# A change to a kernel

A Trainium2 kernel in raw Bass. Each change is traced through the code before it is run; then its result is given, and at the end why.

## The inputs

From the reference program:

~~~python
D_MODEL = 2048
BATCH = 1
SEQ = 256
DEPTH = 2
D_CONV = 512
D_HGRN = 768
D_RET = 768
D_MIX = D_CONV + D_HGRN + D_RET
CONV_WIDTH = 31
HGRN_HEAD_DIM = 128
HGRN_HEADS = D_HGRN // HGRN_HEAD_DIM
RET_HEAD_DIM = 128
RET_HEADS = D_RET // RET_HEAD_DIM
CHUNK = 64
D_FF = 4 * D_MODEL
ROPE_BASE = 10000.0
LN_EPS = 1e-5
DEEPNORM_ALPHA = (2.0 * DEPTH) ** 0.25
DEEPNORM_BETA = (8.0 * DEPTH) ** -0.25
SPLITS = (D_CONV, D_CONV,
          D_HGRN, D_HGRN, D_HGRN, D_HGRN,
          D_RET, D_RET, D_RET, D_RET)
D_IN = sum(SPLITS)
HEAD_DIM = 128
GRID_W = 64
NA_HEADS = 6
NA_WIN_H = 8
NA_WIN_W = 16
DN_HEADS = 6
DN_CONV = 5
DN_CHUNK = 64
MEM_HEADS = 4
MEM_LEN = 256
DIFF_HEADS = 6
DIFF_VDIM = 2 * HEAD_DIM
Q_BLOCK = 128
ROPE_THETA = 10000.0
EPS = 1e-6
N_EVEN = (DEPTH + 1) // 2
N_ODD = DEPTH // 2
NA_W = NA_HEADS * HEAD_DIM
DN_W = DN_HEADS * HEAD_DIM
MEM_W = MEM_HEADS * HEAD_DIM
DIFF_W = DIFF_HEADS * DIFF_VDIM
MIX_W = NA_W + DN_W + MEM_W
def setup_inputs(seed=0):
    out = dict(first_inputs(seed))
    for name, value in second_inputs(seed + 1).items():
        if name != "x":
            out[name + "_2"] = value
    return out
def setup_inputs(seed=0):
    import zlib
    import numpy as np
    out = dict(_drawn_inputs(seed))
    spreads = {}
    factors = {'b_dw': 5.812,
     'conv_ln_g': 8.0,
     'conv_ln_b': 8.0,
     'hgrn_lb': 8.0,
     'hgrn_norm_g': 8.0,
     'ret_gn_g': 8.0,
     'ret_gn_b': 8.0,
     'mem_norm_g_2': 8.0,
     'na_q_norm_2': 8.0,
     'na_k_norm_2': 8.0,
     'na_rpb_2': 8.0,
     'dn_dt_bias_2': 8.0,
     'dn_out_norm_2': 3.271,
     'e_mem_q_norm_2': 8.0,
     'e_mem_k_norm_2': 8.0,
     'df_q_norm_2': 7.211,
     'df_k_norm_2': 8.0,
     'df_subln_2': 12.714,
     'o_mem_q_norm_2': 8.0,
     'o_mem_k_norm_2': 8.0}
    for name, (base, spread) in spreads.items():
        noise = np.random.default_rng([zlib.crc32(name.encode()), seed]).standard_normal(out[name].shape)
        drawn = base * np.exp(spread * noise) if base else spread * noise
        out[name] = __import__('jax').numpy.asarray(drawn.astype(out[name].dtype))
    for name, factor in factors.items():
        out[name] = (out[name] * factor).astype(out[name].dtype)
    return out
~~~

## The kernel

This version passes the check below. Parts that the changes do not touch are left out, as marked.

~~~python
import math
import numpy as np
import concourse.bass as bass
from concourse import mybir
F32 = mybir.dt.float32
F32R = mybir.dt.float32r
I32 = mybir.dt.int32
ACT = mybir.ActivationFunctionType
ALU = mybir.AluOpType
AX_X = mybir.AxisListType.X
P = 128
SEQ = 256
TT = SEQ // P
D = 2048
KT = D // P
NC = 512
# ... lines 17 to 24 left out
D_IN = 2 * CONV_C + 8 * HW
# ... lines 26 to 28 left out
BLOCKS = 8
KB = KT // BLOCKS
AHEAD = 6
# ... lines 32 to 79 left out
def set_up(nc, dram, out):
    k = Core()
    k.nc, k.dram, k.out = nc, dram, out
    k.at = {}
    def sb(name, address, shape, dtype=F32):
        size = 4 * int(np.prod(shape[1:]))
        return nc.alloc_sbuf_tensor_at("sb_" + name, shape, dtype, offset=base + address)
    def small(name, shape, dtype=F32):
        at = k.small
# ... lines 89 to 91 left out
    k.sb, k.sb_small = sb, small
    K = 1024
# ... lines 94 to 100 left out
    k.scratch = 80 * K
    k.p0 = 112 * K
# ... lines 103 to 110 stand in the diff
    k.small, k.small_end = t0 + 2 * K, t0 + 4 * K
    k.stats = small("stats", [P, TT, D // NC, 6])
# ... lines 113 to 127 left out
    k.ps_unit = nc.alloc_psum_tensor("ps_unit", [P, 2, TT, NC], F32)
    k.ps = nc.alloc_psum_tensor("ps_mix", [P, 4, NC], F32)
    def count(*names):
        return (Count(nc.alloc_semaphore(name)) for name in names)
# ... lines 132 to 136 left out
    k.raw_ready = [nc.alloc_semaphore(f"raw_ready{j}") for j in range(BLOCKS)]
    k.hi_ready = nc.alloc_semaphore("hi_ready")
    k.lo_ready = nc.alloc_semaphore("lo_ready")
# ... lines 140 to 147 stand in the diff
    k.stats_units = 0
    k.consts_in, k.row_in, k.eps_set, k.turn_source = count("consts_in", "row_in", "eps_set", "turn_source")
    k.x_in = [Count(nc.alloc_semaphore(f"x_in{c}")) for c in range(D // NC)]
# ... lines 151 to 155 left out
def sp_units(sp, k, weights, units, column=0):
    first = k.block0["sp"]
    k.block0["sp"] += units * BLOCKS
    with sp.Fori(0, units // 2) as i:
        for s in range(2):
            sp_unit(sp, k, weights, 0, i * (2 * BLOCKS) + first, s, i * (2 * NC) + (column + s * NC))
def sp_first_units(sp, k, x, weights):
    w = weights.rearrange("(kt p) n -> p kt n", p=P)
    for c in range(CONV_UNITS * BLOCKS):
        j, at = c % BLOCKS, c // BLOCKS * NC
        if c % 2 == 0 and c // 2 < D // NC:
            cols = slice(c // 2 * NC, (c // 2 + 1) * NC)
# ... lines 168 to 170 left out
    k.block0["sp"] += CONV_UNITS * BLOCKS
def sp_even_out(sp, k, weights):
    first = k.block0["sp"]
    k.block0["sp"] += OUT_UNITS * BLOCKS
    w = weights.rearrange("(kt p) n -> p kt n", p=P)
    for c in range(OUT_UNITS * BLOCKS):
        j, at = c % BLOCKS, c // BLOCKS * NC
        kt = KB * j
# ... lines 179 to 186 left out
def act_split(act, k, b0, c):
    j = c % BLOCKS
    act.wait_ge(k.raw_ready[j], b0 * 2 + 16 * (c // BLOCKS + 1))
    k.nc.scalar.activation(k.w_hi[:, j], k.raw[:, j], ACT.Copy).then_inc(k.hi_ready, 1)
def dve_split(dve, k, b0, c):
    j = c % BLOCKS
    dve.wait_ge(k.hi_ready, b0 + (c + 1))
    k.nc.vector.tensor_tensor(k.w_lo[:, j], k.raw[:, j], k.w_hi[:, j].bitcast(F32), ALU.subtract).then_inc(k.lo_ready, 1)
def pe_block(pe, k, b0, c, hi, lo, tiles=range(TT)):
    s, j = c // BLOCKS % 2, c % BLOCKS
    if 0 in tiles:
        if j == 0:
            pe.wait_ge(k.evacuated, b0 + (c + BLOCKS))
        pe.wait_ge(k.lo_ready, b0 + (c + 1))
    for n in range(KB):
        kt = KB * j + n
        for t in tiles:
            tokens = slice(t * P, (t + 1) * P)
            acc = k.ps_unit[:, s, t, :]
# ... lines 206 to 214 left out
def seam_bank(k, n):
    t, c = SEAM_BANKS[n]
    part = slice(4 * c, 4 * c + 4), slice(t * P, (t + 1) * P)
    return k.ps[:, n % 4, :].rearrange("p (a s) -> p a s", a=4), k.a_hi[:, part[0], part[1]], k.a_lo[:, part[0], part[1]]
def pe_seam_bank(pe, k, tile, n):
    t, c = SEAM_BANKS[n]
    pe.wait_ge(*k.turn_source.next("pe"))
    if n >= 4:
        pe.wait_ge(*k.turn_lo.next("pe bank"))
    for x in range(4):
        last = k.nc.tensor.transpose(k.ps[:, n % 4, x * P:(x + 1) * P], tile(4 * c + x, t), k.ident)
# ... lines 226 to 231 left out
        last = pe_block(pe, k, b0, c0 + j, hi, lo, (0,))
# ... lines 233 to 254 left out
def act_seam_bank(act, k, n):
    bank, hi, _ = seam_bank(k, n)
    act.wait_ge(*k.turned.next("act"))
    k.nc.scalar.activation(hi, bank, ACT.Copy).then_inc(*k.turn_hi.up())
# ... lines 259 to 269 left out
def dve_seam_bank(dve, k, n):
    bank, hi, lo = seam_bank(k, n)
    dve.wait_ge(*k.turn_hi.next("dve"))
    k.nc.vector.tensor_tensor(lo, bank, hi.bitcast(F32), ALU.subtract).then_inc(*k.turn_lo.up())
def dve_seam(dve, k, b0, u, chunk, norm):
    c0 = (u + 1) * BLOCKS
    def statistics(t):
# ... lines 277 to 286 left out
        else:
            ins.then_inc(k.evacuated, BLOCKS)
            dve.wait_ge(k.evacuated, b0 + (u + 3) * BLOCKS)
# ... lines 290 to 368 left out
    first = k.block0["pe"]
# ... lines 370 to 376 left out
def pe_even_out(pe, k, mixed, tile):
    first = k.block0["pe"]
    k.block0["pe"] += OUT_UNITS * BLOCKS
    pe.wait_ge(*k.dn_qs_kept.next("pe", TT))
    for c in range((OUT_UNITS - 1) * BLOCKS):
        for g in {0: (0, 1, 2), 1: (3,), 2: (4,), 4: (5,), 5: (6, 7)}.get(c, ()):
            if g < EVEN_EARLY:
                if g >= 2:
                    pe.wait_ge(*k.turn_lo.next("pe bank"))
# ... lines 386 to 397 left out
    first = k.block0["pe"]
# ... lines 399 to 403 left out
    first = k.block0["act"]
# ... lines 405 to 409 left out
    first = k.block0["dve"]
# ... lines 411 to 417 left out
    last = OUT_UNITS - 1
# ... lines 419 to 422 left out
    first = k.block0["pe"]
# ... lines 424 to 432 left out
    first = k.block0["pe"]
# ... lines 434 to 448 left out
    first = k.block0[who]
# ... lines 450 to 466 left out
class Meanwhile:
# ... lines 468 to 470 left out
        self.first = k.block0[who]
        k.block0[who] += units * BLOCKS
        self.done, self.blocks = 0, units * BLOCKS
# ... lines 474 to 491 left out
    def evacuated(self, units):
        return self.k.evacuated, 2 * BLOCKS + self.first + units * BLOCKS
def wait_unit(eng, k, b0, s):
    eng.wait_ge(k.block_done, b0 + (s + 2) * BLOCKS)
def act_take_proj(act, k, column=0):
    def take(b0, s, i):
        wait_unit(act, k, b0, s)
        k.nc.scalar.activation(k.proj[:, :, bass.ds(i * (2 * NC) + (column + s * NC), NC)], k.ps_unit[:, s],
                               ACT.Copy).then_inc(k.evacuated, BLOCKS)
# ... lines 501 to 509 left out
def residual(dve, k, b0, u, chunk, scale=None):
    wait_unit(dve, k, b0, u)
    cols = bass.ds(chunk * NC, NC)
    add_residual(k, k.x[:, :, cols], k.ps_unit[:, u % 2], scale).then_inc(k.evacuated, BLOCKS)
    dve.wait_ge(k.evacuated, b0 + (u + 3) * BLOCKS)
    for t in range(TT):
        last = k.nc.vector.bn_stats(k.stats[:, t, bass.ds(chunk, 1), :].rearrange("p c s -> p (c s)"), k.x[:, t, cols])
    last.then_inc(k.stats_ready, 1)
def pe_turn_bank(pe, k, tile, g, bank=None):
    if bank is None:
        pe.wait_ge(*k.turn_source.next("pe"))
        if g >= 4:
            pe.wait_ge(*k.turn_lo.next("pe bank"))
        bank = k.ps[:, g % 4, :]
    bank = bank.rearrange("p (a s) -> p a s", a=KB)
# ... lines 525 to 531 left out
def pe_turn_step(pe, k, tile, j):
# ... lines 533 to 535 left out
    if j == BLOCKS - 1:
        k.turn_lo.next("pe bank", 4)
def pe_turn_end(pe, k):
    pe.wait_ge(*k.turn_lo.next("pe", BLOCKS))
    k.turn_lo.next("pe bank", 4)
def act_turn_bank(act, k, g, bank=None):
    act.wait_ge(*k.turned.next("act"))
    bank = k.ps[:, g % 4, :] if bank is None else bank
    k.nc.scalar.activation(k.a_hi[:, KB * g:KB * (g + 1), :],
                           bank.rearrange("p (a s) -> p a s", a=KB), ACT.Copy).then_inc(*k.turn_hi.up())
# ... lines 546 to 548 left out
def dve_turn_bank(dve, k, g, bank=None):
    dve.wait_ge(*k.turn_hi.next("dve"))
    part = slice(KB * g, KB * (g + 1))
    bank = k.ps[:, g % 4, :] if bank is None else bank
    k.nc.vector.tensor_tensor(k.a_lo[:, part, :], bank.rearrange("p (a s) -> p a s", a=KB),
                              k.a_hi[:, part, :].bitcast(F32), ALU.subtract).then_inc(*k.turn_lo.up())
# ... lines 555 to 563 left out
def pool_rows(pool, k, *rows):
    for row, to in zip(rows, (k.gain, k.shift)):
        pool.dma_start(to[:], row.partition_broadcast(P)).then_inc(*k.row_in.up(16))
def no_step(chunk):
    pass
def dve_layer_norm(dve, k, units, done, run=no_blocks, after=no_step):
# ... lines 570 to 573 left out
        last = v.bn_aggr(k.mv[:, t, :], k.stats[:, t].rearrange("p c s -> p (c s)"))
# ... lines 575 to 580 left out
    for c in range(D // NC):
        cols = slice(c * NC, (c + 1) * NC)
        for t in range(TT):
            last = v.scalar_tensor_tensor(k.x[:, t, cols], k.x[:, t, cols], k.mv[:, t, 0:1], k.gain[:, cols],
                                          ALU.subtract, ALU.mult)
# ... lines 586 to 600 left out
def act_scale_residual(act, k, j):
    t, c = divmod(j, D // NC)
    part = k.x[:, t, c * NC:(c + 1) * NC]
    ins = k.nc.scalar.activation(part, part, ACT.Copy, scale=ALPHA)
    if j == BLOCKS - 1:
# ... lines 606 to 611 stand in the diff
    w2_groups = w2.rearrange("(q kt p) n -> p q kt n", kt=KT, p=P)
    w1_rows = w1.rearrange("(kt p) n -> p kt n", p=P)
    with sp.Fori(0, FF_GROUPS) as q:
        b0 = q * (FF_UNITS * BLOCKS) + first
# ... lines 616 to 621 stand in the diff
                    src = w2_groups[:, bass.ds(q, 1), rows, (u - 4) * NC:(u - 3) * NC].rearrange("p q kt n -> p (q kt) n")
                sp.wait_ge(k.block_done, b0 + (u * BLOCKS + j + 1))
                sp.dma_start(k.raw[:, j], src).then_inc(k.raw_ready[j], 16)
def pe_feed_forward(pe, k, layer, tile, between=None, after=None):
# ... lines 626 to 640 stand in the diff
        for u in range(FF_UNITS):
            hi, lo = (k.a_hi, k.a_lo) if u < 4 else (k.f_hi, k.f_lo)
# ... lines 643 to 645 left out
            if after and g0 == FF_GROUPS - 1 and u == FF_UNITS - 1:
                pe_seam_last(pe, k, b0, u, hi, lo, after)
                continue
# ... lines 649 to 656 stand in the diff
                    between(u, j)
                pe_block(pe, k, b0, u * BLOCKS + j, hi, lo)
# ... lines 659 to 666 stand in the diff
    done = layer * FF_GROUPS * 4
    def group(q, between=None, root=None):
        b0 = q * (FF_UNITS * BLOCKS) + first
        n = q * 4 + done
        for u in range(FF_UNITS):
            for j in range(AHEAD, AHEAD + 4):
                act_split(act, k, b0, u * BLOCKS + j)
# ... lines 674 to 682 stand in the diff
                continue
            for j in range(AHEAD + 4, AHEAD + 8):
# ... lines 685 to 694 stand in the diff
    group(0, scale)
    with act.Fori(1, FF_GROUPS - 1) as q:
# ... lines 697 to 713 stand in the diff
    done = layer * FF_GROUPS * 4
    scaled = k.x_scaled.next("dve")
    if norm:
        k.stats_units += FF_GROUPS * OUT_UNITS
    def group(q, between=None, norm=None):
        b0 = q * (FF_UNITS * BLOCKS) + first
        n = q * 4 + done
        for u in range(FF_UNITS):
            for j in range(AHEAD, AHEAD + 4):
                dve_split(dve, k, b0, u * BLOCKS + j)
                if between:
                    between(u, j - AHEAD)
# ... lines 726 to 732 stand in the diff
                dve_seam(dve, k, b0, u, u - 4, norm)
                continue
            for j in range(AHEAD + 4, AHEAD + 8):
                if u >= 4 and j == AHEAD + 7:
                    if u == 4:
                        dve.wait_ge(*scaled)
                    residual(dve, k, b0, u, u - 4)
# ... lines 740 to 745 stand in the diff
CA, CG = 0, CONV_C
HQ, HF, HI, HG = (2 * CONV_C + n * HW for n in range(4))
# ... lines 748 to 756 left out
        at = P * kt if kt < 4 else HQ + P * (kt - 4) if kt < 10 else RQ + P * (kt - 10)
        return k.proj[:, t, at:at + P]
    return tile
def first_buffers(k):
    K = 1024
# ... lines 762 to 784 left out
    k.mem_gain = k.sb("mem_gain", k.p0 + 48 * K, [P, D])
# ... lines 786 to 814 left out
def in_halves(buffer):
    return buffer[:].rearrange("p (x n) -> p x n", x=2)
# ... lines 817 to 832 left out
        last = v.tensor_scalar(k.cos[:, t, :], k.inv_freq[:], k.pos_f[:, t:t + 1], None, ALU.mult)
# ... lines 834 to 838 left out
    first, second = 6.28125, 2029 / 2.0 ** 20
    for part in (first, second, 2 * math.pi - first - second):
# ... lines 841 to 851 left out
def pool_first_rows(pool, k, l):
# ... lines 853 to 864 left out
    for t, first, end in ((0, 0, 4), (1, 4, LEVELS)):
        to = k.proj[:, t, CG:CG + (end - first) * P].rearrange("p (n i) -> p n i", n=end - first)
        pool.dma_start(to, masks[:, first:end, :]).then_inc(*k.h_mask_in.up(16))
def act_conv(act, k, l, run):
    a = k.nc.scalar
    act.wait_ge(*run.evacuated(0))
# ... lines 871 to 885 left out
        last = k.nc.tensor.transpose(k.ps[:, 0, c * 32:(c + 1) * 32], k.conv_rows[:, c * P:(c + 1) * P],
                                     k.ident[0:CONV_W + 1, 0:CONV_W + 1])
# ... lines 888 to 904 left out
def dve_conv(dve, k, l, run):
# ... lines 906 to 917 left out
    sem, done = k.conv_tap.now()
# ... lines 919 to 935 left out
        last = v.bn_aggr(k.conv_mv[:, t, :], k.conv_stats[:, t, :])
# ... lines 937 to 939 left out
    for t in range(TT):
        v.scalar_tensor_tensor(k.proj[:, t, CA:CA + CONV_C], k.ps[:, 1 + t, :], k.conv_mv[:, t, 0:1], k.conv_gain[:],
                               ALU.subtract, ALU.mult).then_inc(*k.dve_step.up())
# ... lines 943 to 948 left out
        last = v.scalar_tensor_tensor(y, y, k.conv_rstd[:, t:t + 1], k.conv_shift[:], ALU.mult, ALU.add)
# ... lines 950 to 956 left out
def pe_hgrn_gates(pe, k, l, run):
# ... lines 958 to 963 left out
    pe.wait_ge(*run.evacuated(3))
    hgrn_turn(k, HF).then_inc(*k.h_fT.up())
def pe_hgrn(pe, k, l, run):
# ... lines 967 to 989 left out
    pe.wait_ge(*run.evacuated(5))
# ... lines 991 to 1027 left out
def act_hgrn(act, k, l, run):
    a = k.nc.scalar
    act.wait_ge(*run.evacuated(2))
# ... lines 1031 to 1038 left out
    act.wait_ge(*run.evacuated(6))
# ... lines 1040 to 1071 left out
def dve_hgrn_gates(dve, k, l, tap):
# ... lines 1073 to 1078 left out
    if tap == 22:
# ... lines 1080 to 1082 left out
        if l:
            dve.wait_ge(*k.h_lbT.next("dve"))
            step(v.tensor_copy(k.h_lb[:], k.ps[:, 3, 0:HEADS * DEPTH].rearrange("p (h n) -> p h n", h=HEADS)))
            v.tensor_tensor(delta, k.h_lb[:, :, 1], k.h_lb[:, :, 0], ALU.subtract).then_inc(*k.h_lb_log.up())
# ... lines 1087 to 1090 left out
    elif tap == 27:
        v.scalar_tensor_tensor(k.h_k, k.h_k, -1.0, in_halves(k.h_d1), ALU.mult, ALU.subtract).then_inc(*k.h_kx.up())
# ... lines 1093 to 1169 left out
        last = v.tensor_tensor(yt, yt, k.h_ms[:, t * HEADS:(t + 1) * HEADS].unsqueeze(2).to_broadcast([P, HEADS, HD]),
                               ALU.mult)
# ... lines 1172 to 1193 left out
        last = g.tensor_tensor(x2, x2, w1, ALU.add)
        step(last)
def pool_retention(pool, k, l):
# ... lines 1197 to 1199 left out
    pool.wait_ge(k.evacuated, 2 * BLOCKS + k.block0["pool"] + RV // NC * BLOCKS)
    pool_rotate(pool, k, RQ)
    pool.sem_inc(*k.r_roped.up())
    pool_rotate(pool, k, RK)
    pool.sem_inc(*k.r_key_roped.up())
# ... lines 1205 to 1208 left out
def pe_retention(pe, k, l, run):
    tensor = k.nc.tensor
    def turn(at, bank):
        for p in range(HEADS // 2):
            for x in range(2):
                for t in range(TT):
                    last = tensor.transpose(k.ps[:, (bank + p) % 4, x * SEQ + t * P:x * SEQ + (t + 1) * P],
                                            pairs_at(k.proj, at)(p)[:, t, x * HD:(x + 1) * HD], k.ident)
        return last
# ... lines 1218 to 1220 left out
    turn(RQ, 0).then_inc(*k.r_qT.up())
# ... lines 1222 to 1224 left out
    turn(RK, 3).then_inc(*k.r_kT.up())
# ... lines 1226 to 1238 left out
    pe.wait_ge(*run.evacuated((RG - HQ + NC - 1) // NC))
# ... lines 1240 to 1250 left out
def act_retention(act, k, l, run):
# ... lines 1252 to 1267 left out
    act.wait_ge(*run.evacuated(run.blocks // BLOCKS))
    a.activation(rg, rg, ACT.Silu).then_inc(*k.r_gate.up())
def dve_retention(dve, k, l, run):
# ... lines 1271 to 1288 left out
        last = v.bn_stats(k.r_stats[:, n, :], o[:, n, :])
    step(last)
    for n in range(TT * HEADS):
        last = v.bn_aggr(k.r_mv[:, n, :], k.r_stats[:, n, :])
# ... lines 1293 to 1303 left out
    dve.sem_inc(*k.turn_source.up(BLOCKS - HEADS // 2))
# ... lines 1305 to 1318 left out
MW = MEM_HEADS * HD
# ... lines 1320 to 1323 left out
DIRS = 2 * HEADS
# ... lines 1325 to 1330 left out
MQ, MG = 8 * HW, 8 * HW + MW
# ... lines 1332 to 1335 left out
    K = 1024
    w, t1 = k.scratch, k.t1
    end = (229368 - k.base) // 32 * 32
    k.kv = k.sb("kv", end - 16 * K, [P, TT, 4 * MW])
    free = end - 16 * K - t1
# ... lines 1341 to 1459 left out
        last = k.nc.scalar.activation(junk[:, t, :], src[:, t, :], ACT.Square, accum_out=k.ss[:, t, 0:1])
# ... lines 1461 to 1469 left out
        last = v.bn_aggr(k.mv[:, t, :], k.stats[:, t].rearrange("p c s -> p (c s)"))
# ... lines 1471 to 1541 left out
    for kt in range(KT):
        k.nc.tensor.matmul(out, k.gw_hi[:, kt, :], k.a_hi[:, kt, :], start=kt == 0, stop=False)
        k.nc.tensor.matmul(out, k.gw_lo[:, kt, :], k.a_hi[:, kt, :], start=False, stop=False)
        last = k.nc.tensor.matmul(out, k.gw_hi[:, kt, :], k.a_lo[:, kt, :], start=False, stop=kt == KT - 1)
# ... lines 1546 to 1549 left out
        last = k.nc.tensor.transpose(k.ps[:, t, 0:DN_GATES], k.gate_rows[:, t * P:(t + 1) * P],
                                     k.ident[0:DN_GATES, 0:DN_GATES])
    last.then_inc(*k.gates_done.up())
def act_gate_split(act, k):
    act.wait_ge(*k.gw_in.next("act", 16))
    k.nc.scalar.activation(k.gw_hi[:], k.gw_raw[:], ACT.Copy).then_inc(*k.gw_hi_ready.up())
# ... lines 1556 to 1565 left out
def act_take_columns(act, k, columns):
    def take(b0, s, i):
        wait_unit(act, k, b0, s)
        at = columns[2 * i + s]
        k.nc.scalar.activation(k.proj[:, :, at:at + NC], k.ps_unit[:, s], ACT.Copy).then_inc(k.evacuated, BLOCKS)
    return take
def act_take_memory(act, k):
    def take(b0, s, i):
        wait_unit(act, k, b0, s)
        k.nc.scalar.activation(k.kv[:, :, bass.ds(i * (2 * NC) + s * NC, NC)], k.ps_unit[:, s],
                               ACT.Copy).then_inc(k.evacuated, BLOCKS)
    return take
def pe_attention(pe, k, maps, arrays, run=no_blocks, apart=0):
    tensor = k.nc.tensor
    _, att_e, att_t = arrays
    def turn(n):
        pe.wait_ge(*k.at_e.next("pe"))
        if n >= 1:
            pe.wait_ge(*k.at_c.next("pe free"))
        for t in range(TT):
            for kt in range(TT):
                last = tensor.transpose(k.ps[:, 2, kt * SEQ + t * P:kt * SEQ + (t + 1) * P],
                                        att_e[:, n % 2, t, kt * P:(kt + 1) * P], k.ident)
        last.then_inc(*k.at_t.up())
# ... lines 1590 to 1669 left out
    last = bias[:, :, :, GRID - 1:]
    return bass.AP(last.tensor, last.offset, [list(step) for step in last.ap[:-1]] + [[-1, GRID]])
# ... lines 1672 to 1680 left out
def pool_even_rows(pool, k):
    d = k.dram
    for to, src in ((k.na_window[:], d["c_window"]), (k.gain_rows[0:1, :], d["na_q_norm_2"]),
# ... lines 1684 to 1688 left out
        pool.dma_start(to, src).then_inc(*k.even_rows_in.up(16))
# ... lines 1690 to 1719 left out
def act_root(act, k, first, n):
    act.wait_ge(*k.act_step.now())
    part = k.head_ss[:, :, first:first + n]
    k.nc.scalar.activation(part, part, ACT.Sqrt, scale=1.0 / HD, bias=k.eps[:, 1:2]).then_inc(*k.heads_rooted.up())
def dve_divide(dve, k, first, n):
    dve.wait_ge(*k.heads_rooted.next("dve"))
    part = k.head_ss[:, :, first:first + n]
    k.nc.vector.reciprocal(part, part).then_inc(*k.dve_step.up())
# ... lines 1728 to 1732 left out
def act_even_inputs(act, k, run):
# ... lines 1734 to 1737 left out
    act.wait_ge(*run.evacuated(0))
# ... lines 1739 to 1750 left out
    def keep(group, to):
        act.wait_ge(*k.dn_turned.next("act"))
        a.activation(to, k.ps[:, group % 4, :].rearrange("p (a s) -> p a s", a=2), ACT.Copy).then_inc(*k.dn_turn_kept.up())
    for part in range(3):
# ... lines 1755 to 1760 left out
        if part == 1:
            act.wait_ge(*run.evacuated(2))
# ... lines 1763 to 1774 left out
        last = a.activation(k.dn_sq[:, t, :], k.proj[:, t, DQ:DQ + 2 * HW], ACT.Square)
# ... lines 1776 to 1780 left out
    act.wait_ge(*run.evacuated(5))
# ... lines 1782 to 1786 left out
    act.wait_ge(*run.evacuated(7))
# ... lines 1788 to 1791 left out
def pe_even_inputs(pe, k, run):
# ... lines 1793 to 1799 left out
        last = tensor.transpose(k.ps[:, 3, c * DN_TAPS:(c + 1) * DN_TAPS], k.dn_rows[:, c * P:(c + 1) * P],
                                k.ident[0:DN_TAPS, 0:DN_TAPS])
    last.then_inc(*k.dn_wT.up())
    pe.wait_ge(*run.evacuated(0))
    run(1)
    groups = 0
    def turn(tile):
        nonlocal groups
        if groups >= 4:
            pe.wait_ge(*k.dn_turn_kept.next("pe"))
        for x in range(2):
            for y in range(2):
                last = tensor.transpose(k.ps[:, groups % 4, x * SEQ + y * P:x * SEQ + (y + 1) * P], tile(x, y), k.ident)
        last.then_inc(*k.dn_turned.up())
        groups += 1
    for part in range(3):
# ... lines 1816 to 1837 left out
    tensor.transpose(k.ps[:, 0, 0:4], k.gain_rows[:], k.ident[0:4, 0:4]).then_inc(*k.att_gainT.up())
    run.rest()
def dve_even_inputs(dve, k, run):
# ... lines 1841 to 1854 left out
    v.tensor_tensor(k.dn_beta[:], k.dn_x[:, :, 0:DIRS], k.dn_sp[:, :, 0:DIRS], ALU.subtract).then_inc(*k.dn_lnb.up())
# ... lines 1856 to 1863 left out
    sem, done = k.dn_tap.now()
    for part in range(3):
        run(6 + THIRD * part - run.done)
        dve.wait_ge(*k.dn_turn_kept.next("dve", 6 if part else 3))
        for tap in range(DN_TAPS):
            for x in range(HEADS):
# ... lines 1870 to 1873 left out
                else:
                    dve.wait_ge(sem, done + HEADS * (DN_TAPS * part + tap - 1) + x + 1)
# ... lines 1876 to 1879 left out
        if part == 0:
            dve.wait_ge(*k.dn_cums.next("dve"))
            sums = k.ps[:, 3, 0:4 * DIRS].rearrange("p (t x n) -> p t x n", t=TT, x=2)
            v.tensor_copy(k.dn_cum[:], sums[:, :, 0, :])
            step(v.tensor_copy(k.dn_total[:], sums[:, :, 1, :]))
            v.tensor_tensor(k.dn_tail[:], k.dn_total[:], k.dn_cum[:], ALU.subtract).then_inc(*k.dn_cum_kept.up())
# ... lines 1886 to 1891 left out
        last = v.tensor_reduce(k.head_ss[:, t, 0:DIRS], k.dn_sq[:, t, :].rearrange("p (n e) -> p n e", n=DIRS), AX_X, ALU.add)
# ... lines 1893 to 1898 left out
        last = scale_heads(k, k.proj, DQ, DIRS, 0, t)
# ... lines 1900 to 1904 left out
        last = v.tensor_scalar(k.att_gain[:, n:n + 1], k.att_gain[:, n:n + 1], k.att_gain[:, n + 1:n + 2], HD ** -0.5,
                               ALU.mult, ALU.mult)
# ... lines 1907 to 1912 left out
        last = scale_heads(k, k.proj, MQ, MEM_HEADS, E_MQ, t)
# ... lines 1914 to 1922 left out
    m, at = 2 * HEADS, 2 * HEADS + MEM_HEADS
# ... lines 1924 to 1933 left out
    for n, (to, _, _, gain) in enumerate(even_pairs(k)):
# ... lines 1935 to 1939 left out
def pe_even_attention(pe, k):
    pe.wait_ge(*k.att_scaled.next("pe"))
    for n, (_, src, h, gain) in enumerate(even_pairs(k)):
        if n == 4:
            pe.wait_ge(k.evacuated, 2 * BLOCKS + k.block0["pe"])
# ... lines 1945 to 1957 left out
    for n, (to, _, _, gain) in enumerate(even_pairs(k)):
# ... lines 1959 to 1981 left out
def pool_delta(pool, k):
# ... lines 1983 to 2000 left out
    for t, first, end in ((0, 0, 4), (1, 4, LEVELS)):
        to = k.proj[:, t, MG:MG + (end - first) * P].rearrange("p (n i) -> p n i", n=end - first)
        pool.dma_start(to, pairs[:, first:end, :]).then_inc(*k.dn_pairs_in.up(16))
    for t in range(TT):
        gate = heads_of(k.proj[:, t, DG:DG + HW])
        last = g.tensor_tensor(gate, gate, k.dn_norm[:].unsqueeze(1).to_broadcast([P, HEADS, HD]), ALU.mult)
# ... lines 2007 to 2017 left out
def act_delta(act, k, run):
    a = k.nc.scalar
    for g in range(HEADS):
        act.wait_ge(*k.dn_qkT.next("act"))
        at = 2 * g % HEADS
        a.activation(k.dn_t[:, 2 * g // HEADS, at:at + 2, :], unit_banks(k)[:, g % 4, :].rearrange("p (a s) -> p a s", a=2),
                     ACT.Copy).then_inc(*k.dn_qkT_kept.up())
    for t in range(TT):
        act.wait_ge(*k.dn_rel.next("act"))
        a.activation(k.dn_dec[t][:], k.dn_dec[t][:], ACT.Exp).then_inc(*k.dn_decay.up())
        a.activation(k.dn_rows_t[:, t], k.ident.unsqueeze(1).to_broadcast([P, DIRS, P]), ACT.Copy).then_inc(*k.dn_unit.up())
    banks = 0
    inverse = (k.dn_inv, k.dn_inv2)
    for n, t in LEVEL_ORDER:
        if n < LEVELS - 1:
            for g in range(3):
                act.wait_ge(*k.dn_m_done.next("act"))
                a.activation(k.dn_m[:, 4 * g:4 * g + 4, :], bank_of(k, banks), ACT.Copy).then_inc(*k.dn_m_kept.up())
                banks += 1
            banks += 3
        if n > 0:
            for g in range(3):
                act.wait_ge(*k.dn_it_done.next("act"))
                a.activation(inverse[t][:, 4 * g:4 * g + 4, :], bank_of(k, banks), ACT.Copy).then_inc(*k.dn_it_kept.up())
                banks += 1
    for d in range(2):
        act.wait_ge(*k.dn_s_done.next("act"))
        a.activation(k.dn_state[:, dirs(d), :], direction(unit_banks(k), d), ACT.Copy).then_inc(*k.dn_s_kept.up())
# ... lines 2046 to 2100 left out
    def group(count, kept, g, left, right, turn=False):
# ... lines 2102 to 2169 left out
def dve_delta(dve, k, run):
# ... lines 2171 to 2200 left out
    for n, t in LEVEL_ORDER:
        if n < LEVELS - 1:
            banks += 3
            for g in range(3):
                dve.wait_ge(*k.dn_up_done.next("dve"))
                part = k.dn_rows_t[:, t, 4 * g:4 * g + 4, :]
                v.tensor_tensor(part, part, bank_of(k, banks), ALU.add).then_inc(*k.dn_rows_kept.up())
# ... lines 2208 to 2268 left out
        at = NQ + P * kt if kt < HEADS else MQ + P * (kt - HEADS) if kt < m else DG + P * (kt - m)
# ... lines 2270 to 2278 left out
def pool_odd_rows(pool, k):
# ... lines 2280 to 2282 left out
    for to, src in ((k.o_rope[:], rope), (k.o_lam_rows[:], lam),
# ... lines 2284 to 2288 left out
        pool.dma_start(to, src).then_inc(*k.o_rows_in.up(16))
def rotate_in_place(own, k, which, at, step, tiles=range(TT), run=no_blocks):
# ... lines 2291 to 2302 left out
        last = own.tensor_tensor(x2, x2, w1, ALU.add)
# ... lines 2304 to 2314 left out
def act_keep_turned(act, k, run, pairs, n):
    for p in range(n):
        act.wait_ge(*k.o_turned.next("act"))
        bank = (k.o_turn_kept.made - k.o_turn_kept.first) % 4
# ... lines 2319 to 2321 left out
def act_odd_attention(act, k, run):
    a = k.nc.scalar
    run(2)
    act.wait_ge(*run.evacuated(0))
# ... lines 2326 to 2337 left out
    act.wait_ge(*run.evacuated(3))
# ... lines 2339 to 2343 left out
    act.wait_ge(*run.evacuated(6))
# ... lines 2345 to 2379 left out
    act.wait_ge(*run.evacuated(12))
# ... lines 2381 to 2394 left out
def pe_odd_attention(pe, k, run):
# ... lines 2396 to 2411 left out
    for n in range(HEADS + 2):
# ... lines 2413 to 2430 left out
        if n >= 2:
            h = n - 2
            if h == 0:
                pe.wait_ge(*run.evacuated(9))
# ... lines 2435 to 2445 left out
def dve_odd_attention(dve, k, run):
# ... lines 2447 to 2454 left out
    for which in range(2):
        for n, (x, part) in enumerate(((0, 0), (1, 1), (1, 0), (0, 1))):
# ... lines 2457 to 2467 left out
        last = scale_heads(k, k.proj, MQ, MEM_HEADS, SS_MQ, t)
# ... lines 2469 to 2471 left out
        last = v.tensor_tensor(mem_q, mem_q, k.o_mem_gain[:].unsqueeze(1).to_broadcast([P, MEM_HEADS, HD]), ALU.mult)
# ... lines 2473 to 2522 left out
    for h in range(HEADS):
        if h % 2 == 0:
            dve.wait_ge(*k.o_gate_done.next("dve"))
        cols = slice(h * 2 * HD, (h + 1) * 2 * HD)
# ... lines 2527 to 2532 left out
        at = OV + P * kt if kt < DIFF_MAPS else MG + P * (kt - DIFF_MAPS)
# ... lines 2534 to 2536 left out
IN_UNITS, OUT_UNITS, MEM_UNITS = D_IN // NC, D // NC, 4 * MW // NC
ODD_UNITS = 4 * DIFF_W // NC
DELTA_UNITS = 4 * HW // NC
FIRST_SUMS = DEPTH * (OUT_UNITS + FF_GROUPS * OUT_UNITS)
# ... lines 2541 to 2543 left out
def rows_tile(buffer):
    return lambda kt, t: buffer[:, t, kt * P:(kt + 1) * P]
def tokens(ap):
    return ap.rearrange("(t p) d -> p t d", p=P)
def two_blocks_kernel(nc, dram, out):
# ... lines 2549 to 2552 left out
    with nc.Block() as block:
        @block.sync
        def _(sp):
            sp.dma_start(k.square[:], d["c_square"].rearrange("p (a b) -> p a b", a=4)).then_inc(*k.consts_in.up(16))
            sp_first_units(sp, k, d["x"][0], d["w_in"][0])
            for l in range(DEPTH):
                if l == 0:
                    sp_units(sp, k, d["w_in"][l], IN_UNITS - CONV_UNITS, CONV_UNITS * NC)
                else:
                    sp_units(sp, k, d["w_in"][l], IN_UNITS)
                sp_units(sp, k, d["w_out"][l], OUT_UNITS)
# ... lines 2564 to 2567 left out
            for at in EVEN_COLUMNS:
                sp_unit(sp, k, d["e_w_in_2"][0], 0, k.block0["sp"], 0, at if at < MQ else at + W_MEM - MQ)
                k.block0["sp"] += BLOCKS
            sp_even_out(sp, k, d["e_w_out_2"][0])
            sp_units(sp, k, d["o_w_in_2"][0], IN_UNITS - ODD_UNITS, MQ)
            sp_units(sp, k, d["o_w_in_2"][0], ODD_UNITS)
            sp_units(sp, k, d["o_w_out_2"][0], OUT_UNITS)
            for c in range(OUT_UNITS):
                sp.wait_ge(k.stats_ready, FIRST_SUMS + OUT_UNITS + c + 1)
                cols = slice(c * NC, (c + 1) * NC)
                sp.dma_start(tokens(k.out[0])[:, :, cols], k.x[:, :, cols]).then_inc(*k.stored.up(16))
# ... lines 2579 to 2585 stand in the diff
                pool.dma_start(k.pos_i[:], d["positions"].rearrange("a (t p) -> p (a t)", p=P)).then_inc(*k.pos_in.up(16))
            pool.dma_start(k.inv_freq[:], d["c_inv_freq"][0].partition_broadcast(P)).then_inc(*k.pos_in.up(16))
            for l in range(DEPTH):
# ... lines 2589 to 2594 left out
                pool_rows(pool, k, d["ln1_g"][l], d["ln1_b"][l])
                pool.wait_ge(*k.turned.next("pool", BLOCKS))
                pool_rows(pool, k, d["ln2_g"][l], d["ln2_b"][l])
                if l == DEPTH - 1:
                    pool.dma_start(k.mem[:], tokens(d["mem_2"][0])).then_inc(*k.mem_in.up(16))
                    pool.dma_start(k.mem_gain[:], d["mem_norm_g_2"].partition_broadcast(P)).then_inc(*k.mem_in.up(16))
                k.block0["pool"] += (IN_UNITS + OUT_UNITS) * BLOCKS
                pool_feed_forward(pool, k, l)
            pool.wait_ge(*k.normed.next("pool", BLOCKS))
            pool_rows(pool, k, d["e_ln_g_2"][0])
            with nc.allow_non_contiguous_dma(reason="24 columns"):
                gates = d["e_w_in_2"][0].rearrange("(kt p) n -> p kt n", p=P)[:, :, W_GATES:W_GATES + DN_GATES]
                pool.dma_start(k.gw_raw[:], gates).then_inc(*k.gw_in.up(16))
            pool.wait_ge(*k.turned.next("pool", 2 * BLOCKS))
# ... lines 2609 to 2616 left out
        def _(act):
            for c in range(AHEAD):
                act_split(act, k, 0, c)
                act_turn_bank(act, k, c)
            for g in range(AHEAD, BLOCKS):
                act_turn_bank(act, k, g)
            act.wait_ge(*k.eps_set.next("act"))
            for l in range(DEPTH):
                split_units(act, k, "act", act_split, CONV_UNITS, act_take_proj(act, k))
                run = Meanwhile(act, k, "act", act_split, IN_UNITS - CONV_UNITS, act_take_proj(act, k, HQ))
# ... lines 2627 to 2648 left out
            run = Meanwhile(act, k, "act", act_split, IN_UNITS - DELTA_UNITS, act_take_columns(act, k, EVEN_COLUMNS))
# ... lines 2650 to 2653 left out
            split_units(act, k, "act", act_split, IN_UNITS - ODD_UNITS, act_take_proj(act, k, MQ))
            act_odd_attention(act, k, Meanwhile(act, k, "act", act_split, ODD_UNITS, act_take_proj(act, k)))
            act_turn(act, k)
            split_units(act, k, "act", act_split, OUT_UNITS, last=True)
        @block.vector
        def _(dve):
            dve.sem_inc(k.evacuated, 2 * BLOCKS)
            dve.sem_inc(k.f_lo_ready, 2)
            dve.wait_ge(*k.consts_in.next("dve", 16))
            for g in range(BLOCKS):
                if g % 2 == 0:
                    dve.wait_ge(*k.x_in[g // 2].next("dve", 16))
                    dve.sem_inc(*k.turn_source.up(2))
                if g < AHEAD:
                    dve_split(dve, k, 0, g)
                dve_turn_bank(dve, k, g)
            for l in range(DEPTH):
                split_units(dve, k, "dve", dve_split, CONV_UNITS)
                run = Meanwhile(dve, k, "dve", dve_split, IN_UNITS - CONV_UNITS)
# ... lines 2673 to 2684 left out
            dve_layer_norm(dve, k, FF_GROUPS * OUT_UNITS, k.normed, run)
# ... lines 2686 to 2694 left out
            run = Meanwhile(dve, k, "dve", dve_split, IN_UNITS - DELTA_UNITS)
# ... lines 2696 to 2699 left out
            split_units(dve, k, "dve", dve_split, IN_UNITS - ODD_UNITS)
            dve_odd_attention(dve, k, Meanwhile(dve, k, "dve", dve_split, ODD_UNITS))
            dve_turn(dve, k)
            split_units(dve, k, "dve", dve_split, OUT_UNITS, dve_take_residual(dve, k), last=True)
# ... lines 2704 to 2710 stand in the diff
                    pe_first_units(pe, k, x_tile(k))
                else:
                    pe_pair_after_seam(pe, k, x_tile(k))
                run = Meanwhile(pe, k, "pe", pe_block, IN_UNITS - CONV_UNITS)
# ... lines 2715 to 2726 left out
            pe_even_inputs(pe, k, Meanwhile(pe, k, "pe", pe_block, IN_UNITS - DELTA_UNITS))
# ... lines 2728 to 2732 left out
            pe_units(pe, k, OUT_UNITS, odd_mix_tile(k))
# ... lines 2734 to 2753 left out
~~~

## The check

Each version is built for the chip and then run in the instruction-level simulator with its race detector on. The run must end, and the outputs must be finite and agree with the reference within bounds. A version can fail by a data race, a semaphore race, a deadlock, NaN or inf, wrong values, a read of memory that it has not written, or a refusal by the build. The simulator fills memory that was never written with NaN and refuses most reads of bytes that still belong to an earlier tile.

## Change 1, to the kernel above

~~~diff
--- before.py
+++ after.py
@@ -103,8 +103,8 @@
     k.proj = sb("proj", k.p0, [P, TT, D_IN])
     k.f_hi = sb("f_hi", k.p0, [P, KT, SEQ], F32R)
     k.f_lo = sb("f_lo", k.p0 + 16 * K, [P, KT, SEQ], F32R)
-    k.relu = sb("relu", k.p0 + 32 * K, [P, 2, TT, NC])
-    k.relu2 = sb("relu2", k.p0 + 40 * K, [P, 2, TT, NC])
+    k.f_out = sb("f_out", k.p0 + 32 * K, [P, 2, TT * NC])
+    k.f_in = sb("f_in", k.p0 + 40 * K, [P, 2, TT * NC])
     t0 = 168 * K
     k.square = sb("square", t0, [P, 4, P])
     k.ident, k.tri, k.tri_t, k.ones = (k.square[:, n, :] for n in range(4))
@@ -140,8 +140,8 @@
     k.block_done = nc.alloc_semaphore("block_done")
     k.evacuated = nc.alloc_semaphore("evacuated")
     k.block0 = dict.fromkeys(("sp", "act", "dve", "pe", "pool"), 0)
+    k.f_moved = [nc.alloc_semaphore(f"f_moved{u}") for u in range(4)]
     k.relu2_ready = nc.alloc_semaphore("relu2_ready")
-    k.f_turned = nc.alloc_semaphore("f_turned")
     k.f_lo_ready = nc.alloc_semaphore("f_lo_ready")
     k.f_hi_ready = nc.alloc_semaphore("f_hi_ready")
     k.stats_ready = nc.alloc_semaphore("stats_ready")
@@ -606,6 +606,19 @@
         ins.then_inc(*k.x_scaled.up())
 FF_GROUPS = D_FF // D
 FF_UNITS = 2 * (D // NC)
+MOVE_AT = 2
+SQ = 32
+def turned_square(k, u, a, b):
+    part = TT * NC // 4
+    return k.f_out[a * SQ:(a + 1) * SQ, u % 2, b * part:(b + 1) * part]
+def moved_square(k, u, a, b):
+    part = TT * NC // 4
+    return k.f_in[b * SQ:(b + 1) * SQ, u % 2, a * part:(a + 1) * part]
+def by_feature(k, u, t):
+    moved = k.f_in[:, u % 2, :].rearrange("p (a t m j) -> p t m a j", a=4, t=TT, m=4)
+    return moved[:, t]
+def feature_rows(k, u):
+    return k.f_out[:, u % 2, :].rearrange("p (m s) -> p m s", m=4)
 def sp_feed_forward(sp, k, w1, w2):
     first = k.block0["sp"]
     k.block0["sp"] += FF_GROUPS * FF_UNITS * BLOCKS
@@ -616,6 +629,11 @@
         for u in range(FF_UNITS):
             for j in range(BLOCKS):
                 rows = slice(KB * j, KB * (j + 1))
+                if 1 <= u <= 4 and j == MOVE_AT:
+                    sp.wait_ge(k.evacuated, b0 + (u + 2) * BLOCKS)
+                    for a in range(4):
+                        for b in range(4):
+                            sp.dma_start(moved_square(k, u - 1, a, b), turned_square(k, u - 1, a, b))                                .then_inc(k.f_moved[u - 1], 16)
                 if u < 4:
                     src = w1_rows[:, rows, bass.ds(q * D + u * NC, NC)]
                 else:
@@ -626,15 +644,6 @@
     first = k.block0["pe"]
     k.block0["pe"] += FF_GROUPS * FF_UNITS * BLOCKS
     done = layer * FF_GROUPS * 4
-    def turn(n, u):
-        pe.wait_ge(k.relu2_ready, n + (u + 3))
-        pe.wait_ge(k.f_lo_ready, n + (u + 1))
-        for kt in range(4):
-            bank = k.ps[:, 2 * (u % 2) + kt // 2, :].rearrange("p (a s) -> p a s", a=2)
-            for t in range(TT):
-                last = k.nc.tensor.transpose(bank[:, kt % 2, t * P:(t + 1) * P],
-                                             k.relu2[:, u % 2, t, kt * P:(kt + 1) * P], k.ident)
-        last.then_inc(k.f_turned, 1)
     def group(q, g0, between=None):
         b0 = q * (FF_UNITS * BLOCKS) + (first + g0 * FF_UNITS * BLOCKS)
         n = q * 4 + (done + g0 * 4)
@@ -649,8 +658,6 @@
             for j in range(BLOCKS):
                 if u == 4 and j == 0:
                     pe.wait_ge(k.f_lo_ready, n + 5)
-                if j == 4 and 1 <= u <= 4:
-                    turn(n, u - 1)
                 if u == 4 and j == 6:
                     pe.wait_ge(k.f_lo_ready, n + 6)
                 if between:
@@ -659,8 +666,6 @@
     group(0, 0)
     for q in range(1, FF_GROUPS):
         group(0, q, between if q == FF_GROUPS - 1 else None)
-def turned_unit(k, u):
-    return k.ps[:, 2 * (u % 2):2 * (u % 2) + 2, :].rearrange("p b (a s) -> p (b a) s", a=2)
 def act_feed_forward(act, k, layer, between=None, root=None):
     first = k.block0["act"]
     k.block0["act"] += FF_GROUPS * FF_UNITS * BLOCKS
@@ -674,9 +679,9 @@
                 if between:
                     between(u, j - AHEAD)
             if 1 <= u <= 4:
-                act.wait_ge(k.f_turned, n + (u + 2))
-                k.nc.scalar.activation(k.f_hi[:, 4 * (u - 1):4 * u, :], turned_unit(k, u - 1),
-                                       ACT.Copy).then_inc(k.f_hi_ready, 1)
+                act.wait_ge(k.relu2_ready, n + u)
+                k.nc.scalar.activation(k.f_hi[:, 4 * (u - 1):4 * u, :], feature_rows(k, u - 1), ACT.Copy)\
+                    .then_inc(k.f_hi_ready, 1)
             if root and u == FF_UNITS - 1:
                 act_split(act, k, b0, u * BLOCKS + AHEAD + 4)
                 act_seam(act, k, b0, FF_UNITS * BLOCKS, root)
@@ -685,10 +690,6 @@
                 act_split(act, k, b0, u * BLOCKS + j)
                 if between:
                     between(u, j - AHEAD)
-            if u < 4:
-                wait_unit(act, k, b0, u)
-                act.wait_ge(k.relu2_ready, n + (u + 1))
-                k.nc.scalar.activation(k.relu[:, u % 2], k.ps_unit[:, u % 2], ACT.Relu).then_inc(k.evacuated, BLOCKS)
     def scale(u, j):
         if u == 1:
             act_scale_residual(act, k, j)
@@ -697,17 +698,17 @@
         group(q)
     group(FF_GROUPS - 1, between, root)
 def pool_feed_forward(pool, k, layer):
-    first = k.block0["pool"]
     k.block0["pool"] += FF_GROUPS * FF_UNITS * BLOCKS
-    done = layer * FF_GROUPS * 4
+    done = layer * FF_GROUPS
     with pool.Fori(0, FF_GROUPS) as q:
-        b0 = q * (FF_UNITS * BLOCKS) + first
-        n = q * 4 + done
+        m = q * 256 + done * 256
         for u in range(4):
-            pool.wait_ge(k.evacuated, b0 + (u + 3) * BLOCKS)
-            pool.wait_ge(k.f_turned, n + (u + 1))
-            k.nc.gpsimd.tensor_tensor(k.relu2[:, u % 2], k.relu[:, u % 2], k.relu[:, u % 2],
-                                      ALU.mult).then_inc(k.relu2_ready, 1)
+            pool.wait_ge(k.f_moved[u], m + 256)
+            for t in range(TT):
+                sums = by_feature(k, u, t)
+                to = feature_rows(k, u)[:, :, t * P:(t + 1) * P].rearrange("p m (a j) -> p m a j", a=4)
+                last = k.nc.gpsimd.scalar_tensor_tensor(to, sums, 0.0, sums, ALU.max, ALU.mult)
+            last.then_inc(k.relu2_ready, 1)
 def dve_feed_forward(dve, k, layer, between=None, norm=None):
     first = k.block0["dve"]
     k.block0["dve"] += FF_GROUPS * FF_UNITS * BLOCKS
@@ -726,7 +727,7 @@
             if 1 <= u <= 4:
                 dve.wait_ge(k.f_hi_ready, n + u)
                 part = slice(4 * (u - 1), 4 * u)
-                k.nc.vector.tensor_tensor(k.f_lo[:, part, :], turned_unit(k, u - 1), k.f_hi[:, part, :].bitcast(F32),
+                k.nc.vector.tensor_tensor(k.f_lo[:, part, :], feature_rows(k, u - 1), k.f_hi[:, part, :].bitcast(F32),
                                           ALU.subtract).then_inc(k.f_lo_ready, 1)
             if norm and u == FF_UNITS - 1:
                 dve_split(dve, k, b0, u * BLOCKS + AHEAD + 4)
@@ -740,6 +741,14 @@
                 dve_split(dve, k, b0, u * BLOCKS + j)
                 if between:
                     between(u, j - AHEAD)
+            if u < 4:
+                wait_unit(dve, k, b0, u)
+                dve.wait_ge(k.f_lo_ready, n + (u + 1))
+                for t in range(TT):
+                    out = k.f_out[:, u % 2, :].rearrange("p (b t m j) -> p t b m j", b=4, t=TT, m=4)[:, t]
+                    sums = k.ps_unit[:, u % 2, t, :].rearrange("p (m b j) -> p b m j", m=4, b=4)
+                    last = k.nc.vector.transpose(out, sums)
+                last.then_inc(k.evacuated, BLOCKS)
     with dve.Fori(0, FF_GROUPS - 1) as q:
         group(q)
     group(FF_GROUPS - 1, between, norm)
@@ -2579,7 +2588,6 @@
             sp.wait_ge(*k.stored.now())
         @block.gpsimd
         def _(pool):
-            pool.sem_inc(k.relu2_ready, 2)
             nc.gpsimd.memset(k.eps[:, 0:1], LN_EPS)
             nc.gpsimd.memset(k.eps[:, 1:2], EPS).then_inc(*k.eps_set.up())
             with nc.allow_non_contiguous_dma(reason="positions"):
@@ -2704,7 +2712,6 @@
         @block.tensor
         def _(pe):
             pe.sem_inc(k.block_done, BLOCKS)
-            pe.sem_inc(k.f_turned, 2)
             pe.wait_ge(*k.consts_in.next("pe", 16))
             for l in range(DEPTH):
                 if l == 0:
~~~

### Trace

1. The diff in order.
   - `relu`/`relu2` become `f_out`/`f_in`, `[P, 2, 1024]` F32 at p0+32K and p0+40K.
   - `f_moved[0..3]` are allocated; `f_turned` is removed.
   - New helpers `turned_square`, `moved_square`, `by_feature`, `feature_rows`, and `MOVE_AT = 2`.
   - SP: 16 moves per unit, behind a wait on `evacuated`, for `1 <= u <= 4` at `j == MOVE_AT`.
   - PE: `turn` and its calls go.
   - ACT: `f_hi` now comes from `feature_rows` after `relu2_ready`; the Relu evacuation goes.
   - Pool: waits `f_moved[u]`, two `scalar_tensor_tensor` per unit.
   - DVE: `f_lo` from `feature_rows`; a new 32x32 transpose evacuation at the end of units 0..3.
   - The initial increments of `relu2_ready` and `f_turned` go.

2. Sizes. Each new buffer is 2 x 1024 x 4 = 8192 bytes per partition: 32K..40K and 40K..48K from p0, the same bytes as `relu` and `relu2`. No space growth.

3. Index mapping. Does the feature order survive? DVE transposes 32x32 blocks. Input order is (b, m, j) over column m*128+b*32+j; output column is b*256+t*128+m*32+j. So `f_out[a*32+jj, b*256+t*128+m*32+ii]` holds token t*128+a*32+ii, feature m*128+b*32+jj. The move with `part` = 256 takes rows of a, column band b, to rows of b, column band a. Then `f_in[b*32+jj, a*256+t*128+m*32+ii]` has the feature b*32+jj on the partition. `by_feature` yields (m, a, j) and the target column is m*256+t*128+a*32+j. Sample: token 200 (t=1, a=2, ii=8), feature 300 (m=2, b=1, jj=12) lands at partition 44, column 512+128+64+8 = 712, which is m=2, s=200. The layout is right, and max(x,0)*x is the squared relu.

4. Operands. Pool touches only SBUF (`f_in`, `f_out`). The DVE transpose has one PSUM input and an SBUF output in 4-byte elements. Each access has three free dims. The SBUF sides of the DMAs use plain partition slices in dim 0. The Trainium skill's DVE page lists the vector transpose as 32x32 blocks only, which is what the layout assumes. It gives no dtype refusal.

5. Pool's counts. Each unit's moves add 16*16 = 256 to `f_moved[u]` per group. Pool's wait is `m + 256` with m = (q + 4*layer)*256: first trip 256; q=2 of layer 0, 768; last trip of layer 1, 2048. Full totals of the moves in flight; the DMA page warns that with two DMAs in flight on one semaphore a smaller count can be filled by the other DMA. Could group q+1 add to it early? Its moves need the next evacuation of unit u, behind an `f_lo` that follows Pool's work, so no.

6. `relu2_ready` without its initial 2: ACT in unit u waits n+u; unit u-1 is Pool's increment number n+u. Exact. `f_lo_ready` starts at 2; the evacuation waits n+u+1, meaning n+u-1 units of `f_lo` made, so unit u-2 is finished.

7. Reuse of slot u%2. `f_lo` of u-2 being finished implies `f_hi` of u-2 finished, Pool's write and `f_in` read done, and the earlier moves landed. The new write of `f_out` and the new move into `f_in` are therefore ordered.

8. SP's new wait in numbers. `evacuated` starts at 16 (`dve.sem_inc(k.evacuated, 2 * BLOCKS)`) and stands at b0+16 when all earlier units are out. Unit 0's evacuation raises it to b0+24. SP at u=1, j=2 waits `b0 + (u + 2) * BLOCKS` = b0+24: exactly unit 0. The target is right; the question is whether unit 0 can be evacuated while SP stands there.

9. What SP has issued at that point. The inserted wait precedes the `dma_start` into `k.raw[:, j]` of the same (u, j). Loads issued in this group are c = 0..7 of unit 0 and c = 8, 9 of unit 1. The load of c = 10 into `raw[2]` comes after the wait and the 16 moves.

10. What DVE does before evacuating unit 0. In `group`, u=0: `for j in range(AHEAD, AHEAD + 4)` splits c = 6, 7, 8, 9. No `f_lo` since u=0. Then `for j in range(AHEAD + 4, AHEAD + 8)` calls `dve_split(dve, k, b0, u * BLOCKS + j)` for c = 10, 11, 12, 13. Only after that loop, at its outer indentation, comes `if u < 4: wait_unit(...)` with the transposes and `then_inc(k.evacuated, BLOCKS)`.

11. Does `dve_split` of c = 10 need SP's held load? It waits `hi_ready` >= b0+11. That is ACT's increment for c = 10, and `act_split` waits `raw_ready[2]` >= 2*b0 + 16*(10//8+1) = 2*b0+32. The loads of `raw[2]` made so far give 2*b0 from earlier units plus 16 from c = 2, so 2*b0+16. The missing 16 is the load of c = 10, behind SP's wait.

12. Is there another source for either count? All block numbers start from `block0` = 0 in every engine, and `sp_first_units` loads from c = 0, so there is no SP lead beyond this numbering. SP's own wait `block_done >= b0 + (u*8+j+1)` with its initial 8 agrees: block c is loaded once c-8 is done. Does someone else raise `evacuated` in the group? ACT's Relu evacuation was removed, and `residual` acts only for u >= 4. PE can finish unit 0's eight blocks from c = 0..7 already split, but PE does not increment `evacuated`.

13. The circle: SP waits for `evacuated` b0+24; DVE must first pass the split of c = 10; that needs ACT's split of c = 10; that needs SP's load of c = 10. The old code had the evacuation behind ACT's splits up to 13 too, but SP did not wait on it, so loading ran on. A middle trip is alike: SP at u=3, j=2 needs unit 2, whose evacuation follows the split of c = 29, while SP has loaded to c = 25. At u=4 the need is unit 3, behind c = 37, with loads only to 33.

14. Weighing. The mapping, counts and slot reuse close. The circle is met in the first feed-forward group of layer 0, on every schedule, before any move is issued. Less certain is only whether the builder takes each new operand; nothing printed refuses one. The forecast is a deadlock at SP's new `evacuated` wait.

Verdict before the run: it deadlocks (chance of passing: 3 in 100).

### Result

The version was refused by the build.

~~~text
AssertionError: scalar_tensor_tensor: in0 lowers to [[2048, 128], [32, 4], [256, 4], [1, 32]], which has 3 free dimensions of more than one element; the compiler back end takes at most two besides the partition dimension (contiguous dimensions merge: slice or rearrange the operand so that they do, or issue one scalar_tensor_tensor per outer index) (the compiler back end: "ScalarTensorTensor instruction requires 2D or 3D inputs")
  line 2758, in kernel: two_blocks_kernel(nc, dram, out)
  line 2589, in two_blocks_kernel: @block.gpsimd
  line 2610, in _: pool_feed_forward(pool, k, l)
  line 710, in pool_feed_forward: last = k.nc.gpsimd.scalar_tensor_tensor(to, sums, 0.0, sums, ALU.max, ALU.mult)
~~~

## Trying a fix

The message concerns Pool's squared relu. `in0` is `by_feature(k, u, t)`: `[2048, 128]` is the partition dimension, then m steps 32, a steps 256 and j steps 1. In the order (m, a, j) none of these merge, so three free dimensions remain where `scalar_tensor_tensor` may have two. The output steps m by 256 and merges a with j. Change 1 set this off. One instruction per a leaves m and j, which merge on input and stay two dimensions on output. The new transpose's `sums` has the same shape, steps 32, 128 and 1; one transpose per b cuts it to two. Behind the refusal stands the circle of steps 9 to 13: evacuation of unit u follows the split of block 8u+13, so SP must load through j = 5 of the next unit before waiting. `MOVE_AT` must be 6.

~~~diff
--- before.py
+++ after.py
@@ -607,5 +607,5 @@
 FF_GROUPS = D_FF // D
 FF_UNITS = 2 * (D // NC)
-MOVE_AT = 2
+MOVE_AT = 6
 SQ = 32
 def turned_square(k, u, a, b):
@@ -706,7 +706,8 @@
             pool.wait_ge(k.f_moved[u], m + 256)
             for t in range(TT):
-                sums = by_feature(k, u, t)
-                to = feature_rows(k, u)[:, :, t * P:(t + 1) * P].rearrange("p m (a j) -> p m a j", a=4)
-                last = k.nc.gpsimd.scalar_tensor_tensor(to, sums, 0.0, sums, ALU.max, ALU.mult)
+                for a in range(4):
+                    sums = by_feature(k, u, t)[:, :, a, :]
+                    to = feature_rows(k, u)[:, :, t * P + a * SQ:t * P + (a + 1) * SQ]
+                    last = k.nc.gpsimd.scalar_tensor_tensor(to, sums, 0.0, sums, ALU.max, ALU.mult)
             last.then_inc(k.relu2_ready, 1)
 def dve_feed_forward(dve, k, layer, between=None, norm=None):
@@ -748,5 +749,6 @@
                     out = k.f_out[:, u % 2, :].rearrange("p (b t m j) -> p t b m j", b=4, t=TT, m=4)[:, t]
                     sums = k.ps_unit[:, u % 2, t, :].rearrange("p (m b j) -> p b m j", m=4, b=4)
-                    last = k.nc.vector.transpose(out, sums)
+                    for b in range(4):
+                        last = k.nc.vector.transpose(out[:, b], sums[:, b])
                 last.then_inc(k.evacuated, BLOCKS)
     with dve.Fori(0, FF_GROUPS - 1) as q:
~~~

Each Pool and transpose operand now has at most two free dimensions, and the bytes covered stay the same. With `MOVE_AT` at 6 SP has loaded block 8u+13 before it waits for unit u, so DVE can reach the evacuation; PE needs the last `f_lo` only at u = 4, j = 6, while DVE's earlier splits need block 33. The semaphore counts do not change. The remaining risk is a builder rule on the transpose or the Pool instruction, or an ordering in left-out lines. Chance of passing: 66 in 100.

The patched version was refused by the build.

~~~text
ValueError: I-2781: Engine Pool is invalid for TensorScalarPtr instruction. Must be DVE. A scalar_tensor_tensor runs only on the Vector engine (DVE), and the compiler refuses the program. Use nc.vector.scalar_tensor_tensor
  line 2760, in kernel: two_blocks_kernel(nc, dram, out)
  line 2591, in two_blocks_kernel: @block.gpsimd
  line 2612, in _: pool_feed_forward(pool, k, l)
  line 711, in pool_feed_forward: last = k.nc.gpsimd.scalar_tensor_tensor(to, sums, 0.0, sums, ALU.max, ALU.mult)
~~~

### A second try, on top of the first

The first refusal is gone: the dimension rule passed, and a second one that it hid shows on the same Pool line. `scalar_tensor_tensor` is a Vector instruction whatever its operands, and change 1 put it on Pool to get max(x, 0) * x in one step. Pool's printed `tensor_tensor` takes the product, as the removed `relu2` code did, so the relu must be made earlier. Moving everything to DVE would take away Pool's waits on `f_moved`. ACT can instead apply `ACT.Relu` in place to `ps_unit[:, u % 2]` at the end of unit u, the place where it evacuated before. A repair has to hold DVE's transposes behind that write. `f_relu` rises once per unit, so the count after unit u is n + u + 1, with no initial increment. Pool then squares what was moved.

~~~diff
--- before.py
+++ after.py
@@ -142,4 +142,5 @@
     k.block0 = dict.fromkeys(("sp", "act", "dve", "pe", "pool"), 0)
     k.f_moved = [nc.alloc_semaphore(f"f_moved{u}") for u in range(4)]
+    k.f_relu = nc.alloc_semaphore("f_relu")
     k.relu2_ready = nc.alloc_semaphore("relu2_ready")
     k.f_lo_ready = nc.alloc_semaphore("f_lo_ready")
@@ -691,4 +692,7 @@
                 if between:
                     between(u, j - AHEAD)
+            if u < 4:
+                wait_unit(act, k, b0, u)
+                k.nc.scalar.activation(k.ps_unit[:, u % 2], k.ps_unit[:, u % 2], ACT.Relu).then_inc(k.f_relu, 1)
     def scale(u, j):
         if u == 1:
@@ -709,5 +713,5 @@
                     sums = by_feature(k, u, t)[:, :, a, :]
                     to = feature_rows(k, u)[:, :, t * P + a * SQ:t * P + (a + 1) * SQ]
-                    last = k.nc.gpsimd.scalar_tensor_tensor(to, sums, 0.0, sums, ALU.max, ALU.mult)
+                    last = k.nc.gpsimd.tensor_tensor(to, sums, sums, ALU.mult)
             last.then_inc(k.relu2_ready, 1)
 def dve_feed_forward(dve, k, layer, between=None, norm=None):
@@ -746,4 +750,5 @@
                 wait_unit(dve, k, b0, u)
                 dve.wait_ge(k.f_lo_ready, n + (u + 1))
+                dve.wait_ge(k.f_relu, n + (u + 1))
                 for t in range(TT):
                     out = k.f_out[:, u % 2, :].rearrange("p (b t m j) -> p t b m j", b=4, t=TT, m=4)[:, t]
~~~

Pool now issues only an instruction it already uses elsewhere. ACT's wait is for unit u's blocks, which need splits up to 8u+7, and ACT has made them up to 8u+13, so no new circle forms. PE writes the bank again only after `evacuated`, which follows the transposes and so the relu. `relu` followed by the square gives the same values. The risks left are the builder's view of the transpose, which no run has reached, and orderings in left-out lines. Chance of passing: 66 in 100.

The patched version passed the check.

The run confirms that the build takes the Pool `tensor_tensor` and that the whole repair passes; the patched version was not run on a chip. It cures both refusals and gives up change 1's one-instruction squared relu and its removal of ACT's Relu pass over PSUM; ACT's `f_hi` copy still reads SBUF, and the transposes stay off PE. "`MOVE_AT` must be 6" is too strong, since 7 also opens the circle. No run tested `MOVE_AT` or the transpose split alone.

## Why change 1 failed

Two build rules decide the case, and both come from the messages: `scalar_tensor_tensor` takes at most two unmerged free dimensions per operand, and it runs only on the Vector engine. A merge needs the outer step to equal the next step times its count. Before the change Pool squared `relu[:, u % 2]` with `tensor_tensor`, one contiguous run of 1024 on an engine that has the instruction.

On a chip. The build refuses this version, so no program exists and nothing reaches a chip.

The trace in hindsight. Step 4 went wrong: "Each access has three free dims" was written down and closed without asking how many `scalar_tensor_tensor` takes. It is also imprecise, since `to` and the transpose's `out` each merge to two. The step checked that Pool touches only SBUF, but not that Pool has this instruction; the second refusal shows that it has not. Pool's printed arithmetic uses `tensor_tensor`, which was a reason to leave that question open. Step 14 then let "nothing printed refuses one" stand for acceptance, and ranked a run-time deadlock above a build check, which is always met first.

The circle of steps 8 to 13 recounts correctly from the code, but no run reached it. The patched version does not have it: with `MOVE_AT` at 6, SP has issued the loads through c = 13 before it waits for unit 0, and c = 13 is the last split before that evacuation.

To carry over. When a change issues a `scalar_tensor_tensor`, check first that the issuing engine has the instruction. Then write each step and count, merge what is contiguous, and check that at most two free dimensions remain for every operand, before tracing any run-time order.
